# A change to a kernel

A Trainium2 kernel in raw Bass. Each change is traced through the code before it is run; then its result is given, and at the end why.

## The inputs

From the reference program:

~~~python
D_MODEL = 1024
BATCH = 1
SEQ = 256
DEPTH = 1
DEC_BATCH = 8
DEC_SEQ = 1
PAST_LEN = 2048
PAGE_SIZE = 128
N_META = 16
D_POOL = D_MODEL // 2
N_POOL_GROUPS = 4
POOL_GROUP = D_POOL // N_POOL_GROUPS
POOL_WINDOWS = (2, 4, 8, 16)
POOL_BUF = max(POOL_WINDOWS) - 1
D_CONV = D_MODEL // 2
CONV_WIDTH = 3
CONV_BUF = CONV_WIDTH - 1
D_IN_PROJ = D_POOL + 3 * D_CONV + 2 * D_MODEL
N_EXPERTS = 32
TOP_K = 4
D_FF = D_MODEL
SWIGLU_LIMIT = 7.0
SWIGLU_ALPHA = 1.702
MOE_BLOCK = 128
RMS_EPS = 1e-5
kernel_name = 'hybrid_pool_shortconv_moe_step'
_drawn_inputs = setup_inputs
def setup_inputs(seed: int = 0) -> dict:
    key = jax.random.key(seed)
    ks = jax.random.split(key, 24)
    n = jax.random.normal
    f32 = jnp.float32
    return {
        'x_prompt': n(ks[0], (BATCH, SEQ, D_MODEL), f32),
        'x_sample': n(ks[1], (DEC_BATCH, DEC_SEQ, D_MODEL), f32),
        'state_pool': n(ks[2], (DEPTH, DEC_BATCH, POOL_BUF, D_POOL), f32),
        'state_conv': n(ks[3], (DEPTH, DEC_BATCH, CONV_BUF, D_CONV), f32),
        'meta_tokens': n(ks[4], (N_META, D_MODEL), f32),
        'g_mix': 1.0 + 0.01 * n(ks[5], (DEPTH, D_MODEL), f32),
        'w_in': n(ks[6], (DEPTH, D_MODEL, D_IN_PROJ), f32) * D_MODEL ** -0.5,
        'w_pool_grp': n(ks[7], (DEPTH, N_POOL_GROUPS, POOL_GROUP, POOL_GROUP), f32) * POOL_GROUP ** -0.5,
        'pool_scale': 1.0 + 0.02 * n(ks[8], (DEPTH, D_POOL), f32),
        'w_pool_up': n(ks[9], (DEPTH, D_POOL, D_MODEL), f32) * D_POOL ** -0.5,
        'w_conv': n(ks[10], (DEPTH, CONV_WIDTH, D_CONV), f32) * CONV_WIDTH ** -0.5,
        'w_conv_out': n(ks[11], (DEPTH, D_CONV, D_MODEL), f32) * D_CONV ** -0.5,
        'w_o': n(ks[12], (DEPTH, D_MODEL, D_MODEL), f32) * D_MODEL ** -0.5,
        'g_ffn': 1.0 + 0.01 * n(ks[13], (DEPTH, D_MODEL), f32),
        'w_router': n(ks[14], (DEPTH, D_MODEL, N_EXPERTS), f32) * D_MODEL ** -0.5,
        'b_router': 0.01 * n(ks[15], (DEPTH, N_EXPERTS), f32),
        'w_gu': n(ks[16], (DEPTH, N_EXPERTS, D_MODEL, 2 * D_FF), f32) * D_MODEL ** -0.5,
        'b_gu': 0.01 * n(ks[17], (DEPTH, N_EXPERTS, 2 * D_FF), f32),
        'w_down': n(ks[18], (DEPTH, N_EXPERTS, D_FF, D_MODEL), f32) * D_FF ** -0.5,
        'b_down': 0.01 * n(ks[19], (DEPTH, N_EXPERTS, D_MODEL), f32),
        'g_final': 1.0 + 0.01 * n(ks[20], (D_MODEL,), f32),
    }
def setup_inputs(seed=0):
    import zlib
    import numpy as np
    out = dict(_drawn_inputs(seed))
    spreads = {}
    factors = {'b_gu': 8.0, 'b_down': 8.0, 'g_final': 5.868}
    for name, (base, spread) in spreads.items():
        noise = np.random.default_rng([zlib.crc32(name.encode()), seed]).standard_normal(out[name].shape)
        drawn = base * np.exp(spread * noise) if base else spread * noise
        out[name] = __import__('jax').numpy.asarray(drawn.astype(out[name].dtype))
    for name, factor in factors.items():
        out[name] = (out[name] * factor).astype(out[name].dtype)
    return out
~~~

## The kernel

This version passes the check below. Parts that the changes do not touch are left out, as marked.

~~~python
from contextlib import ExitStack
import concourse.bass as bass
from concourse import mybir
ALU = mybir.AluOpType
ACT = mybir.ActivationFunctionType
AXX = mybir.AxisListType.X
F32 = mybir.dt.float32
F32R = mybir.dt.float32r
BF16 = mybir.dt.bfloat16
I32 = mybir.dt.int32
U32 = mybir.dt.uint32
P = 128
D = 1024
KT = D // P
HALF = 512
CH = HALF // P
# ... lines 17 to 19 left out
NT = 3
WINDOWS = (2, 4, 8, 16)
PBUF, CBUF, CW = 15, 2, 3
E, TOPK = 32, 4
SLOTS = 64
ROUNDS = -(-TOK // SLOTS)
# ... lines 26 to 32 left out
LAST_BANKS = (6, 0, 2)
# ... lines 34 to 46 left out
def build(nc, x_prompt, x_sample, state_pool, state_conv, meta_tokens, g_mix, w_in, w_pool_grp, pool_scale,
          w_pool_up, w_conv, w_conv_out, w_o, g_ffn, w_router, b_router, w_gu, b_gu, w_down, b_down, g_final,
          y_prompt, y_sample, new_pool_prompt, new_conv_prompt, new_pool_sample, new_conv_sample):
    with ExitStack() as ctx:
        def sb(name, shape, dt=F32):
            return ctx.enter_context(nc.sbuf_tensor(name, shape, dt))
        def sem(name):
            return ctx.enter_context(nc.semaphore(name))
        with nc.sbuf_tensor("win_low", [P, WIN_SLOTS, 2 * D], F32R) as win_low, \
                nc.sbuf_tensor("win_high", [P, 2, 2 * D], F32R) as win_high, \
# ... lines 57 to 61 left out
                nc.sbuf_tensor("between", [P, 14336 - 10880 - 3 * CH * TOK], F32), \
                nc.sbuf_tensor("pa_high", [P, CH, TOK], F32R) as pa_high, \
                nc.sbuf_tensor("end_of_ring", [P, 8 * 2 * D - 14336 - CH * TOK], F32), \
                nc.sbuf_tensor("h_low", [P, KT, COLS], F32R) as h_low, \
                nc.sbuf_tensor("rest_of_half", [P, CH * D - KT * COLS], F32), \
                nc.sbuf_tensor("pool_low", [P, CH, D], F32R) as pool_low:
            pass
        with nc.sbuf_tensor("first_slots", [P, 4, 2 * D], F32), \
                nc.sbuf_tensor("wo_high_1", [P, KT, HALF], F32R) as wo_high_1, \
                nc.sbuf_tensor("wo_low_1", [P, KT, HALF], F32R) as wo_low_1, \
                nc.sbuf_tensor("second_slots", [P, 7, 2 * D], F32), \
                nc.sbuf_tensor("m_low", [P, KT, PROMPT], F32R) as m_low, \
                nc.sbuf_tensor("wo_low_0", [P, KT, HALF], F32R) as wo_low_0, \
                nc.sbuf_tensor("wo_high_0", [P, KT, HALF], F32R) as wo_high_0:
            pass
        gu_ring = sb("gu_ring", [P, 2 * KT, 2 * D])
        down_ring = sb("down_ring", [P, KT, D])
        Y = sb("Y", [P, NT, D])
        with nc.sbuf_tensor("m_high", [P, 7, HALF], F32R) as m_high:
            pass
        XP = sb("XP", [P, 7, D], BF16)
# ... lines 83 to 86 left out
        slot_no = sb("slot_no", [P, 2 * SLOTS])
        pick = sb("pick", [P, NT, SLOTS], BF16)
        first_scale = sb("first_scale", [P, 1])
        pick_twice = sb("pick_twice", [P, NT, 2 * SLOTS])
        XgT = sb("XgT", [P, KT, SLOTS])
# ... lines 92 to 96 left out
        spread = sb("spread", [P, NT, P], F32R)
        spread_last = sb("spread_last", [P, NT, P], F32R)
        slot_gate = sb("slot_gate", [P, 1])
        slot_gate_last = sb("slot_gate_last", [P, 1])
        actT = sb("actT", [P, CH, 2, SLOTS])
        with nc.sbuf_tensor("rest_high", [P, HALF], F32) as rest_high, \
                nc.sbuf_tensor("rest_low", [P, HALF], F32) as rest_low:
            pass
        tail_rows = rest_high
        y_high = sb("y_high", [P, HALF], F32R)
        y_low = sb("y_low", [P, HALF], F32R)
# ... lines 108 to 112 left out
        PS = ctx.enter_context(nc.psum_tensor("PS", [P, 8, HALF], F32))
        hgu = work[:, 0:1024]
        sig = work[:, 1024:1536]
        act_last = work[:, HALF:2 * HALF].rearrange("p (j h s) -> p j h s", j=CH, h=2)
        poolT = work[:, 0:480].rearrange("p (c b r) -> p c b r", c=CH, r=PBUF)
        convT = work[:, 480:544].rearrange("p (c b r) -> p c b r", c=CH, r=CBUF)
        tails = sb("tails", [P, CH, TAILS])
        u_cols, cv_cols = tails[:, :, 0:PBUF + SAMPLE], tails[:, :, PBUF + SAMPLE:TAILS]
        scr_a = work[:, 1568:1840]
        scr_b = work[:, 1840:2112]
        x2T = work[:, 0:KT * TOK].rearrange("p (k t) -> p k t", t=TOK)
# ... lines 124 to 129 stand in the diff
        bT = low[:, 4480:5536].rearrange("p (k t) -> p k t", t=TOK)
        cvT = low[:, 5536:6656].rearrange("p (k t) -> p k t", t=COLS)
        gatesT = low[:, 6656:10880].rearrange("p (k t) -> p k t", t=TOK)
        pmT = low[:, 10880:11936].rearrange("p (k t) -> p k t", t=TOK)
        paT = low[:, 11936:12992].rearrange("p (k t) -> p k t", t=TOK)
        cbT = low[:, 12992:14048].rearrange("p (k t) -> p k t", t=TOK)
        mT = low[:, 14336:16384].rearrange("p (k t) -> p k t", t=PROMPT)
        bgu_rows = low[:, 6656:6656 + HALF]
# ... lines 138 to 140 left out
        g_mix_row = work[0:1, 0:D]
        one_row = work[0:1, D:D + P]
# ... lines 143 to 147 left out
        samp_second = sb("samp_second", [SAMPLE, HALF], BF16)
        XN1 = low[:, 10880:13952].rearrange("p (t n) -> p t n", t=NT)
        samp_stage = work[0:SAMPLE, 0:D]
# ... lines 151 to 154 left out
        rests = {(2, 0): rest_high[:], (2, 1): rest_low[:],
                 (0, 0): actT[:].rearrange("p j h s -> p (j h s)"), (0, 1): XgT[:].rearrange("p k s -> p (k s)"),
# ... lines 157 to 167 left out
        pick_first = route(1, SLOTS)
# ... lines 169 to 180 left out
        wo_half = [down_ring[:, 0:CH, :].rearrange("p a b -> p (a b)").rearrange("p (k n) -> p k n", k=KT),
                   gu_ring[:, 6:8, :].rearrange("p a b -> p (a b)").rearrange("p (k n) -> p k n", k=KT)]
# ... lines 183 to 187 left out
        pool_up = down_ring[:, CH:2 * CH, :]
        pool_high = by_rows(win_low[:, 4:6, :])
        conv_out, conv_low, conv_high = gu_ring[:, 0:2, :], win_low[:, 0:2, :], win_low[:, 2:4, :]
# ... lines 191 to 273 left out
        beside_landed = sem("beside_landed")
        next_landed = sem("next_landed")
        down_landed = [sem(f"down_landed{h}") for h in range(2)]
        gu_used = sem("gu_used")
        down_used = sem("down_used")
# ... lines 279 to 285 left out
        spread_ready = sem("spread_ready")
        gate_kept = sem("gate_kept")
# ... lines 288 to 296 left out
        sig_ready = sem("sig_ready")
        gu_product = sem("gu_product")
        act_ready = sem("act_ready")
        high_ready = sem("high_ready")
        low_ready = sem("low_ready")
        scattered = sem("scattered")
        added = sem("added")
# ... lines 304 to 309 stand in the diff
                [h[:, :, COLS - SAMPLE:COLS], h[:, :, 0:META]]
        def turned_pieces():
            last = PS[:, 3, 0:KT * (SAMPLE + META)].rearrange("p (k t) -> p k t", k=KT)
            return [PS[:, 4 + q, :].rearrange("p (k t) -> p k t", k=CH) for q in range(4)] + \
                [last[:, :, 0:SAMPLE], last[:, :, SAMPLE:SAMPLE + META]]
        def first_column(n):
            return (0, NEAR, META, NEAR)[n // 4] if n < 16 else META
# ... lines 317 to 324 left out
        def _(sp):
            sp.dma_start(g_mix_row, g_mix).then_inc(gmix_landed, 16)
            sp.dma_start(Y[:, 0, :], x_prompt[0, 0:P, :]).then_inc(x_landed[0], 16)
            def load_rows():
                for c in range(CH):
                    sp.dma_start(bgu_rows[E * c:E * c + E, :], b_gu[0, :, HALF * c:HALF * c + HALF]
# ... lines 331 to 337 left out
            for b in range(NCHUNK // 2):
                if b >= WIN_SLOTS:
                    sp.wait_ge(z_done, 2 * (b - WIN_SLOTS) + 2)
                sp.dma_start(gu_ring[:, b % WIN_SLOTS, :].rearrange("p (k n) -> p k n", k=KT),
# ... lines 342 to 347 left out
            def load_wo(h):
                sp.dma_start(wo_half[h], w_o[0].rearrange("(k p) n -> p k n", p=P)[:, :, HALF * h:HALF * h + HALF]
                             ).then_inc(wo_landed[h], 16)
            def load_first_rows(e, rows, js, signal):
                src = w_down[0, e, 0:HALF, :].rearrange("(p j) n -> p j n", j=CH)
                sp.dma_start(rows, src[:, js, :]).then_inc(signal, 16)
            load_first_rows(0, down_beside[:], slice(0, 2), beside_landed)
            sp.wait_ge(z_done, 28)
            for h in range(2):
                sp.dma_start(half_of(conv_out, h),
                             w_conv_out[0].rearrange("(k p) n -> p k n", p=P)[:, :, HALF * h:HALF * h + HALF]
                             ).then_inc(convout_landed[h], 16)
            sp.wait_ge(z_done, 32)
            def load_row(e, parity, k):
                m, r = divmod(k, 2)
                sp.dma_start(gu_ring[:, KT * parity + k, :],
                             w_gu[0, e, 2 * P * m:2 * P * m + 2 * P, :].rearrange("(p r) n -> p r n", r=2)[:, r, :]
                             ).then_inc(gu_landed[CH * parity + m], 16)
            def load_gu(e, parity, m):
                src = w_gu[0, bass.ds(e, 1), 2 * P * m:2 * P * m + 2 * P, :].rearrange("a (p r) n -> (a p) (r n)", r=2)
                sp.dma_start(gu_ring[:, KT * parity + 2 * m:KT * parity + 2 * m + 2, :].rearrange("p s n -> p (s n)"),
                             src).then_inc(gu_landed[CH * parity + m], 16)
            def load_down(e, h, dynamic):
                rows = slice(HALF * h, HALF * h + HALF)
                src = w_down[0, bass.ds(e, 1), rows, :].rearrange("a (p j) n -> (a p) (j n)", j=CH) \
                    if dynamic else w_down[0, e, rows, :].rearrange("(p j) n -> p (j n)", j=CH)
                sp.dma_start(down_ring[:, CH * h:CH * h + CH, :].rearrange("p j n -> p (j n)"), src
# ... lines 375 to 394 left out
            load_first_rows(0, down_ring[:, 2:4, :], slice(2, 4), down_landed[0])
            load_first_rows(1, down_ring[:, 0:2, :], slice(0, 2), next_landed)
# ... lines 397 to 405 left out
            def item_down(i, e):
                for h in range(2):
                    sp.wait_ge(down_used, 4 * i + (2 * h - 2))
                    load_down(e, h, True)
            def item_gu(i, e, parity, chunks=range(CH)):
                for m in chunks:
                    sp.wait_ge(gu_used, 8 * i + (2 * m - 14))
                    load_gu(e, parity, m)
            for k in range(2):
                sp.wait_ge(gu_used, k + 1)
# ... lines 416 to 418 left out
            sp.wait_ge(down_used, 2)
            load_first_rows(1, down_ring[:, 2:4, :], slice(2, 4), down_landed[0])
            sp.wait_ge(down_used, 4)
# ... lines 422 to 460 left out
            more = sp.value_load(more_sb[0:1, 0:1], min_val=0, max_val=ROUNDS - 1)
# ... lines 462 to 472 left out
            sp.wait_ge(gu_used, more * (8 * E) + 8 * (E - 1))
            for q in range(CH):
                h, j = q // 2, 2 * (q % 2)
                sp.dma_start(down_last[:, 2 * q:2 * q + 2, :],
                             w_down[0, E - 1, HALF * h:HALF * h + HALF, :].rearrange("(p j) n -> p j n", j=CH
                                                                                     )[:, j:j + 2, :]
                             ).then_inc(last_landed[q], 16)
# ... lines 480 to 488 left out
        def _(pool):
# ... lines 490 to 500 left out
            nc.gpsimd.tensor_copy(slot_no[:], scr_a.bitcast(I32)[:, 0:2 * SLOTS]).then_inc(consts, 1)
# ... lines 502 to 504 left out
            nc.gpsimd.tensor_copy(first_chunk(win_high[:, 0, :]), first_chunk(gu_ring[:, 0, :])).then_inc(win_first, 1)
# ... lines 506 to 511 left out
        def _(act):
# ... lines 513 to 520 left out
            for t in range(NT):
# ... lines 522 to 525 left out
                nc.scalar.activation(stat[rows, 2, t:t + 1], stat[rows, 0, t:t + 1], ACT.Sqrt, scale=1.0 / D,
                                     bias=eps[rows, :]).then_inc(rooted, 1)
            def by_chunk(block, half):
                return block.rearrange("p (k n) -> p k n", k=KT)[:, :, P * half:P * half + P]
            def round_half(half):
                act.wait_ge(win_landed[0], 16)
                nc.scalar.activation(by_chunk(win_high[:, 0, :], half), by_chunk(gu_ring[:, 0, :], half),
                                     ACT.Copy).then_inc(win_rounded, 1)
            def round_block(b):
# ... lines 535 to 537 left out
                nc.scalar.activation(win_high[:, b % 2, :], gu_ring[:, b % WIN_SLOTS, :],
                                     ACT.Copy).then_inc(win_rounded, 1)
            def round_up(half):
                act.wait_ge(up_landed, 16)
                nc.scalar.activation(pool_high[:, 2 * half:2 * half + 2, :], pool_up[:, 2 * half:2 * half + 2, :],
                                     ACT.Copy).then_inc(up_rounded, 1)
            def round_convout(half):
                act.wait_ge(convout_landed[half], 16)
                nc.scalar.activation(conv_high[:, half, :], conv_out[:, half, :], ACT.Copy).then_inc(convout_rounded, 1)
            def keep_z(n):
                if n < 12:
                    dst = (uT, cT[:, :, NEAR:COLS], bT)[n // 4]
                    act.wait_ge(z_done, n + 1)
                    nc.scalar.activation(dst[:, n % 4, :], PS[:, n % 4, 0:COLS - first_column(n)],
                                         ACT.Copy).then_inc(z_kept, 1)
# ... lines 553 to 555 left out
            for n, (high, turned) in enumerate(zip(h_pieces(h_high), turned_pieces())):
                act.wait_ge(x_turned, min(n + 1, 5))
                nc.scalar.activation(high, turned, ACT.Copy).then_inc(h_rounded, 1)
# ... lines 559 to 563 left out
            for b in range(NCHUNK // 2):
# ... lines 565 to 570 left out
                if b == 12:
                    round_up(0)
                    act.wait_ge(pa_ready, 4)
                    nc.scalar.activation(pa_high[:], paT, ACT.Copy).then_inc(pa_rounded, 1)
                if b == 13:
                    round_up(1)
                    nc.scalar.activation(cb_high[:], cbT, ACT.Copy).then_inc(cb_rounded, 1)
# ... lines 578 to 586 left out
            def round_wo(h, j):
                act.wait_ge(wo_landed[h], 16)
                nc.scalar.activation(wo_high[h][:, 4 * j:4 * j + 4, :], wo_half[h][:, 4 * j:4 * j + 4, :],
                                     ACT.Copy).then_inc(wo_rounded, 1)
            def round_m(k):
                act.wait_ge(summed, k + 1)
                nc.scalar.activation(m_high_of(k), mT[:, k, :].rearrange("p (t n) -> p t n", t=2),
                                     ACT.Copy).then_inc(m_rounded, 1)
# ... lines 595 to 606 left out
            for q in range(4):
                nc.scalar.activation(samp_stage[:, 256 * q:256 * q + 256], PS[32 * q:32 * q + SAMPLE, 4, 0:256],
                                     ACT.Copy).then_inc(samp_staged, 1)
            def root(n, t, squares):
# ... lines 611 to 613 left out
                nc.scalar.activation(stat[rows, 2, t:t + 1], stat[rows, 0, t:t + 1], ACT.Sqrt, scale=1.0 / D,
                                     bias=eps[rows, :]).then_inc(rooted, 1)
# ... lines 616 to 621 left out
            def half_root(n, t):
                rows = slice(0, P if t < 2 else SAMPLE)
                act.wait_ge(squared, NT + n + 1)
                nc.scalar.activation(stat[rows, 2, t:t + 1], stat[rows, 0, t:t + 1], ACT.Sqrt, scale=1.0 / D,
                                     bias=stat[rows, 1, t:t + 1]).then_inc(rooted, 1)
            def part(n, t, h):
# ... lines 628 to 632 left out
            def next_part(n, t, h):
# ... lines 634 to 636 left out
                nc.scalar.activation(dst, rests[(t, h)][rows, :], ACT.Copy).then_inc(second_part, 1)
            def keep_turned(n, t, h):
                act.wait_ge(x2_turned, n + 1)
                if t < 2:
                    nc.scalar.activation(x2T[:, CH * h:CH * h + CH, P * t:P * t + P],
                                         PS[:, TURN_BANKS[t][h], :].rearrange("p (k t) -> p k t", k=CH),
                                         ACT.Copy).then_inc(x2_kept, 1)
                else:
                    nc.scalar.activation(x2T[:, :, 2 * P:TOK],
                                         PS[:, 4, 0:KT * SAMPLE].rearrange("p (k t) -> p k t", k=KT),
                                         ACT.Copy).then_inc(x2_kept, 1)
# ... lines 648 to 657 left out
            for h in range(2):
                part(h, 2, h)
# ... lines 660 to 663 left out
            part(2, 0, 0)
            part(3, 0, 1)
# ... lines 666 to 679 left out
            for h in range(2):
                part(4 + h, 1, h)
# ... lines 682 to 686 left out
            def back(i, way=spread, gate=slot_gate, bank=4):
                act.wait_ge(spread_turned, i + 1)
                nc.scalar.activation(way[:].rearrange("p t s -> p (t s)"), PS[:, bank, 0:NT * P],
                                     ACT.Copy).then_inc(spread_ready, 1)
                nc.scalar.activation(gate[:], PS[:, bank, NT * P:NT * P + 1], ACT.Copy).then_inc(spread_ready, 1)
            def high(i, gate=slot_gate, bank=4):
                act.wait_ge(down_used, 4 * i + 4)
                act.wait_ge(spread_ready, 2 * i + 2)
                nc.scalar.activation(y_high[:], PS[:, bank, :], ACT.Copy, scale=gate[:]).then_inc(high_ready, 1)
            def sigmoid(i):
                act.wait_ge(g_ready, i + 1)
                nc.scalar.activation(sig, hgu[:, 0:HALF], ACT.Sigmoid, scale=ALPHA).then_inc(sig_ready, 1)
            def keep_gate(i, first, before=0):
                if not first:
                    sigmoid(before)
                act.wait_ge(gu_used, 8 * i + 8)
                if not first:
                    act.wait_ge(act_ready, before + 1)
                nc.scalar.activation(hgu[:, 0:HALF], PS[:, 0, :], ACT.Copy).then_inc(gate_kept, 1)
                if not first:
                    back(before)
            def item(i, before):
                keep_gate(i, False, before)
                high(before)
            act.wait_ge(tails_turned, 1)
            act.wait_ge(third_part, 6)
            nc.scalar.activation(tail_rows[0:TAILS, :], PS[0:TAILS, 3, :], ACT.Copy).then_inc(tails_kept, 1)
# ... lines 714 to 719 left out
            keep_gate(0, True)
            act.wait_ge(gt_turned, 1)
            act.wait_ge(gt_kept, 1)
            for t in range(NT):
                cols = P if t < 2 else SAMPLE
                nc.scalar.activation(GT[t][:, 0:cols], PS[0:E, 4, P * t:P * t + cols], ACT.Copy).then_inc(gt_kept, 1)
            act.wait_ge(stored, 16 * 6)
            item(1, 0)
            act.wait_ge(more_ready, 1)
            more = act.value_load(more_sb[0:1, 0:1], min_val=0, max_val=ROUNDS - 1)
# ... lines 730 to 744 stand in the diff
            mm = nc.tensor.matmul
            pe.wait_ge(gmix_landed, 16)
            pe.wait_ge(dve, 1)
            for h in range(2):
                last = mm(PS[:, h, :], one_row, g_mix_row[:, HALF * h:HALF * h + HALF], start=True, stop=True)
            last.then_inc(gmix_spread, 1)
            pe.wait_ge(consts, 8)
            def warm(n):
                for _ in range(n):
                    mm(PS[:, 2, 0:P], ident[:], ident[:], start=True, stop=True)
# ... lines 755 to 785 left out
            for n in range(NCHUNK):
# ... lines 787 to 792 left out
                w_high, w_low = (part.rearrange("p (k n) -> p k n", k=KT)
                                 for part in (win_high[:, b % 2, :], win_low[:, b % WIN_SLOTS, :]))
                parts = ((w_high, h_high), (w_high, h_low), (w_low, h_high))
                def product(k, part, first, final):
                    w, h = parts[part]
                    return mm(PS[:, n % 4, 0:COLS - lo], w[:, k, P * (n % 2):P * (n % 2) + P], h[:, k, lo:COLS],
                              start=first, stop=final)
                if n < 2:
                    for part in range(3):
                        pe.wait_ge(*((win_rounded if n else win_first, 1), (h_ready, 6), (win_ready, n + 1))[part])
                        if part == 0:
                            pe.wait_ge(h_rounded, 6)
                        for k in range(KT):
                            last = product(k, part, k == 0 and part == 0, k == KT - 1 and part == 2)
                else:
                    pe.wait_ge(win_ready, b + 2)
                    for k in range(KT):
                        for part in range(3):
                            last = product(k, part, k == 0 and part == 0, k == KT - 1 and part == 2)
                last.then_inc(z_done, 1)
                if n == 23:
# ... lines 814 to 816 left out
                    for g in range(CH):
                        mm(PS[:, 4 + g, 0:TOK], grp[:, g, :], pmT[:, g, :], start=True, stop=True
                           ).then_inc(grp_done, 1)
            def branch(n, m, of, weights, values):
                parts = tuple(zip(weights, values))
                for k in range(CH):
                    for part, (w, x) in enumerate(parts):
                        last = mm(PS[:, 4 + n % 4, 0:TOK], of(w, k, m), x[:, k, :],
                                  start=(k == 0 and part == 0), stop=(k == CH - 1 and part == 2))
# ... lines 826 to 896 left out
            for k in range(KT):
                for q in range(4):
                    last = mm(PS[32 * q:32 * q + SAMPLE, 4, 0:256], mT_samp[:, k, :],
# ... lines 900 to 938 left out
            def first_rows(k):
                return PS[:, FIRST_BANKS[k // CH], SLOTS * (k % CH):SLOTS * (k % CH) + SLOTS]
            def gather_parts(k, parts, first, final, rows=None):
                m, q = divmod(k, 2)
                for n, (part, t) in enumerate(parts):
                    last = mm(rows if rows is not None else PS[:, 5, SLOTS * k:SLOTS * k + SLOTS],
                              XP[:, part, 2 * P * m:2 * P * m + 2 * P].rearrange("t (p r) -> t r p", r=2)[:, q, :],
# ... lines 946 to 960 left out
            for k in range(KT):
                last = mm(first_rows(k), by_row(P, 1, k), pick_first, start=False, stop=(k % CH == CH - 1))
# ... lines 963 to 974 left out
            def scatter(t, way=spread, bank=6, bias=False):
                halves = [(h, slice(SLOTS * h, SLOTS * h + SLOTS)) for h in range(2)]
                if bias:
                    for h, _ in halves:
                        mm(PS[:, bank + h, :], GT[t], bdown_rows[t][:, HALF * h:HALF * h + HALF],
                           start=True, stop=False)
                for h, rows in halves:
                    mm(PS[:, bank + h, :], way[rows, t, :], y_high[rows, :], start=not bias, stop=False)
# ... lines 983 to 994 stand in the diff
                    if by_halves and k == CH:
                        pe.wait_ge(xg_ready, 1)
                    if k % 2 == 0:
                        by_row = 16 if k == 0 and u == 0 and two_before is not None else 0
                        pe.wait_ge(gu_landed[CH * u + k // 2], landed + by_row)
                    w = gu_ring[:, KT * u + k, :]
                    for b in range(2):
                        for h in range(2):
                            last = mm(PS[SLOTS * h:SLOTS * h + SLOTS, b, :], XgT[:, k, :],
                                      w[:, D * b + HALF * h:D * b + HALF * h + HALF],
                                      start=(k == 0), stop=(k == KT - 1))
# ... lines 1006 to 1011 stand in the diff
                    nc.tensor.transpose(PS[:, bank, P * t:P * t + P], pick_twice[:, t, :], ident[:])
                for t in range(NT):
# ... lines 1014 to 1025 stand in the diff
                    elif not landed and f % CH == 0:
                        pe.wait_ge(down_landed[f // CH], 16 * i + 16)
                    for h in range(2):
                        last = mm(PS[SLOTS * h:SLOTS * h + SLOTS, bank, :], acts[:, f % 4, f // 4, :],
# ... lines 1030 to 1039 stand in the diff
                for j in range(CH):
                    last = nc.tensor.transpose(PS[:, 2, P * j:P * j + P], by_j[:, 0, j, :], ident[:])
                last.then_inc(gate_turned, 1)
                pe.wait_ge(up_kept, i + 1)
                for j in range(CH):
                    last = nc.tensor.transpose(PS[:, 3, P * j:P * j + P], by_j[:, 1, j, :], ident[:])
                last.then_inc(up_turned, 1)
            def item(i, u, landed, before=None, two_before=None, bias=None):
                gate_up(i, u, landed, two_before, bias)
                if before is not None:
                    way_back(before)
                pe.wait_ge(pick_ready, i + 2)
                gather()
                if before is not None:
                    down(before, beside=(type(before) is int and before == 0))
                turn(i)
            gate_up(0, 0, 32, None)
# ... lines 1057 to 1061 left out
            item(1, 1, 32, 0)
            pe.wait_ge(next_landed, 16)
            pe.wait_ge(more_ready, 1)
            more = pe.value_load(more_sb[0:1, 0:1], min_val=0, max_val=ROUNDS - 1)
            with pe.Fori(0, more * (E // 2) + (E // 2 - 3)) as pair:
                item(2 * pair + 2, 0, 16 * pair + 48, 2 * pair + 1, 2 * pair)
                item(2 * pair + 3, 1, 16 * pair + 48, 2 * pair + 2, 2 * pair + 1)
            def from_end(n):
                return more * E + (E - n)
            last, before, two_before = from_end(1), from_end(2), from_end(3)
            landed = more * (8 * E) + (8 * E + 16)
            pe.wait_ge(gt_kept, NT + 1)
            pe.wait_ge(late_landed, 80)
# ... lines 1075 to 1091 stand in the diff
            count = [0]
            def step(ins):
                count[0] += 1
                ins.then_inc(dve, 1)
                v.wait_ge(dve, count[0])
            def mark(ins):
                count[0] += 1
# ... lines 1099 to 1104 left out
            nc.vector.memset(done_mark[:], 0.0).then_inc(added, 1)
# ... lines 1106 to 1118 left out
            for t in range(NT):
                rows = slice(0, P if t < 2 else SAMPLE + META)
# ... lines 1121 to 1124 left out
                stt(XN1[rows, t, :], Y[rows, t, :], stat[rows, 3, t:t + 1], g_mix_all[rows, :], ALU.mult,
                    ALU.mult).then_inc(normed, 1)
            def by_chunk(block, half):
                return block.rearrange("p (k n) -> p k n", k=KT)[:, :, P * half:P * half + P]
            def low_half(half):
                v.wait_ge(win_rounded if half else win_first, 1)
                tt(by_chunk(win_low[:, 0, :], half), by_chunk(gu_ring[:, 0, :], half),
                   by_chunk(win_high[:, 0, :], half).bitcast(F32), ALU.subtract).then_inc(win_ready, 1)
            def low_block(b):
                v.wait_ge(win_rounded, b + 1)
                tt(win_low[:, b % WIN_SLOTS, :], gu_ring[:, b % WIN_SLOTS, :],
                   win_high[:, b % 2, :].bitcast(F32), ALU.subtract).then_inc(win_ready, 1)
            for n, (turned, high, rest) in enumerate(zip(turned_pieces(), h_pieces(h_high), h_pieces(h_low))):
                v.wait_ge(h_rounded, n + 1 if n < 4 else 6)
                tt(rest, turned, high.bitcast(F32), ALU.subtract).then_inc(h_ready, 1)
# ... lines 1140 to 1142 left out
            def up_rest(half):
                v.wait_ge(up_rounded, half + 1)
                rows = slice(2 * half, 2 * half + 2)
# ... lines 1146 to 1152 left out
            def pooling(g, w):
# ... lines 1154 to 1159 left out
                step(stt(pmT[:, g, 0:PROMPT], src[:, META:end], 1.0 / w, uT[:, g, META:end], ALU.mult,
# ... lines 1161 to 1163 left out
                stt(pmT[:, g, PROMPT:TOK], scr_a[:, 0:SAMPLE], 1.0 / w, uT[:, g, end:COLS], ALU.mult,
                    ALU.subtract).then_inc(pm_ready, 1)
                v.wait_ge(pm_ready, g + 1)
            def gated_value(c):
                v.wait_ge(z_done, 13 + c)
                tt(cvT[:, c, NEAR:COLS], PS[:, c, 0:COLS - NEAR], cT[:, c, NEAR:COLS], ALU.mult).then_inc(cv_done, 1)
            def convolution(c):
# ... lines 1171 to 1174 left out
                mark(ts(acc, cv[:, META - 2:end - 2], tap[0], None, ALU.mult))
                step(ts(accs, convT[:, c, :, 0], tap[0], None, ALU.mult))
                mark(stt(acc, cv[:, META - 1:end - 1], tap[1], acc, ALU.mult, ALU.add))
                step(stt(accs, convT[:, c, :, 1], tap[1], accs, ALU.mult, ALU.add))
                mark(stt(acc, cv[:, META:end], tap[2], acc, ALU.mult, ALU.add))
                step(stt(accs, cv[:, end:COLS], tap[2], accs, ALU.mult, ALU.add))
                tt(cbT[:, c, :], scr_a[:, 0:TOK], bT[:, c, :], ALU.mult).then_inc(cb_ready, 1)
# ... lines 1182 to 1214 left out
            for m in range(KT):
                v.wait_ge(pooled, m + 1)
                tt(gatesT[:, m, :], PS[:, 4 + m % 4, 0:TOK], gatesT[:, m, :], ALU.mult).then_inc(gated, 1)
# ... lines 1218 to 1237 left out
            tt(wr[:], wr[:], g_ffn_cols.unsqueeze(2).to_broadcast([P, KT, E]), ALU.mult).then_inc(wr_ready, 1)
# ... lines 1239 to 1253 left out
            def half_mean(n, t):
                rows = slice(0, P if t < 2 else SAMPLE)
                v.wait_ge(squared, NT + (1, 3, 4)[n])
                ts(stat[rows, 1, t:t + 1], stat[rows, 0, t:t + 1], 1.0 / D, EPS, ALU.mult, ALU.add).then_inc(meaned, 1)
# ... lines 1258 to 1338 left out
            tt(first_scale[:], mask_small[:, 1, 0:1], stat[:, 3, 1:2], ALU.mult).then_inc(scale_ready, 1)
            v.wait_ge(scale_ready, 1)
            v.wait_ge(ranks, 3)
            stt(pick_first, slot_no[:, 0:SLOTS], PS[:, RANK_BANKS[1], E:E + 1],
                first_scale[:].to_broadcast([P, SLOTS]), ALU.is_equal, ALU.mult).then_inc(pick_ready, 1)
            def keep_gathered(count):
                v.wait_ge(gathered, count)
                tt(XgT[:], PS[:, 5, :].rearrange("p (k s) -> p k s", k=KT),
                   g_ffn_cols.unsqueeze(2).to_broadcast([P, KT, SLOTS]), ALU.mult).then_inc(xg_ready, 1)
# ... lines 1348 to 1350 left out
            for h, (wait, signal) in enumerate(((first_gathered, first_half_ready), (gathered, xg_ready))):
                ks = slice(CH * h, CH * h + CH)
                v.wait_ge(wait, 1)
                tt(XgT[:, ks, :], PS[:, FIRST_BANKS[h], 0:CH * SLOTS].rearrange("p (k s) -> p k s", k=CH),
                   g_ffn_cols[:, ks].unsqueeze(2).to_broadcast([P, CH, SLOTS]), ALU.mult).then_inc(signal, 1)
# ... lines 1356 to 1361 left out
            def make_pick(i):
# ... lines 1363 to 1365 left out
                tt(pick[:], slot_no[:, 0:SLOTS].unsqueeze(1).to_broadcast([P, NT, SLOTS]),
                   cur[:].unsqueeze(2).to_broadcast([P, NT, SLOTS]), ALU.is_equal).then_inc(pick_ready, 1)
            def make_twice(i):
                nc.vector.tensor_copy(cur_back[:], of_expert(i)).then_inc(back_ready, 1)
                v.wait_ge(back_ready, 2 * i + 1)
                ts(of_expert(i)[:, 0:NT], cur_back[:, 0:NT], -1.0 * SLOTS, None, ALU.add).then_inc(back_ready, 1)
                v.wait_ge(back_ready, 2 * i + 2)
                tt(pick_twice[:], slot_no[:].unsqueeze(1).to_broadcast([P, NT, 2 * SLOTS]),
                   cur_back[:, 0:NT].unsqueeze(2).to_broadcast([P, NT, 2 * SLOTS]), ALU.is_equal
                   ).then_inc(twice_ready, 1)
# ... lines 1376 to 1379 left out
            step(tt(ex, ex, mask_small[:], ALU.mult))
            step(nc.vector.tensor_reduce(exs, ex, AXX, ALU.add))
            step(ts(exs, exs, 0.5, None, ALU.max))
            step(nc.vector.reciprocal(exs, exs))
            tt(G, ex, exs.unsqueeze(2).to_broadcast([P, NT, E]), ALU.mult).then_inc(mask_ready, 1)
            v.wait_ge(mask_ready, 4)
            for t in range(NT):
                rows = slice(0, P if t < 2 else SAMPLE)
# ... lines 1388 to 1396 left out
            more = v.value_load(more_sb[0:1, 0:1], min_val=0, max_val=ROUNDS - 1)
            def add_rows(i, t, bank=6):
                rows = slice(0, P if t < 2 else SAMPLE)
                v.wait_ge(scattered, 3 * i + (t + 1))
                tt(Y[rows, t, :].rearrange("p (h n) -> p h n", h=2), PS[rows, bank:bank + 2, :],
                   Y[rows, t, :].rearrange("p (h n) -> p h n", h=2), ALU.add).then_inc(added, 1)
            gate, up = hgu[:, 0:HALF], hgu[:, HALF:2 * HALF]
            def biased(b, e):
                bias = bias_gu[:, e, b, :, :].rearrange("p j h -> p (j h)") if type(e) is int else \
                    bias_gu[:, bass.ds(e, 1), b, :, :].rearrange("p a j h -> p (a j h)")
                tt(hgu[:, HALF * b:HALF * b + HALF].rearrange("p (c s) -> p c s", s=SLOTS),
                   PS[:, 2 + b, :].rearrange("p (c s) -> p c s", s=SLOTS),
                   bias.unsqueeze(2).to_broadcast([P, 8, SLOTS]), ALU.add).then_inc((g_biased, u_biased)[b], 1)
            def swiglu(i, e, acts=actT[:]):
                v.wait_ge(gate_turned, i + 1)
                v.wait_ge(up_turned, i + 1)
                biased(0, e)
                v.wait_ge(g_biased, i + 1)
                ts(gate, gate, LIMIT, None, ALU.min).then_inc(g_ready, 1)
                biased(1, e)
                v.wait_ge(u_biased, i + 1)
                ts(up, up, LIMIT, -LIMIT, ALU.min, ALU.max).then_inc(u_ready, 1)
                v.wait_ge(u_ready, i + 1)
                v.wait_ge(g_ready, i + 1)
                stt(up, up, 1.0, gate, ALU.add, ALU.mult).then_inc(gu_product, 1)
                v.wait_ge(gu_product, i + 1)
                v.wait_ge(sig_ready, i + 1)
                tt(acts.rearrange("p j h s -> p (j h s)"), up, sig, ALU.mult).then_inc(act_ready, 1)
            def low_part(i, gate=slot_gate, bank=4):
                v.wait_ge(high_ready, i + 1)
                stt(y_low[:], PS[:, bank, :], gate[:], y_high[:].bitcast(F32), ALU.mult,
                    ALU.subtract).then_inc(low_ready, 1)
            def keep_up(i, before=None):
                v.wait_ge(gu_used, 8 * i + 8)
                if before is not None:
                    v.wait_ge(act_ready, before + 1)
                nc.vector.tensor_copy(up, PS[:, 1, :]).then_inc(up_kept, 1)
            def item(i, after, before=None, e_before=0, two_before=None):
                if before is not None:
                    swiglu(before, e_before)
                if two_before is not None:
                    for t in range(NT):
                        add_rows(two_before, t)
                if before is not None:
                    make_twice(before)
                if after is not None and (type(after) is not int or after > 1):
                    make_pick(after)
                keep_up(i, before)
                if after is not None:
                    keep_gathered(after + 1)
                if after is not None and before is not None:
                    low_part(before)
            item(0, 1)
            item(1, 2, 0)
# ... lines 1451 to 1466 stand in the diff
                v.wait_ge(rooted, 2 * NT + t + 1)
                nc.vector.reciprocal(stat[rows, 3, t:t + 1], stat[rows, 2, t:t + 1]).then_inc(normed, 1)
                v.wait_ge(normed, 2 * NT + t + 1)
                stt(Y[rows, t, :], Y[rows, t, :], stat[rows, 3, t:t + 1], g_fin_all[rows, :], ALU.mult,
                    ALU.mult).then_inc(fin, 1)
_INS = ['x_prompt', 'x_sample', 'state_pool', 'state_conv', 'meta_tokens', 'g_mix', 'w_in', 'w_pool_grp', 'pool_scale',
        'w_pool_up', 'w_conv', 'w_conv_out', 'w_o', 'g_ffn', 'w_router', 'b_router', 'w_gu', 'b_gu', 'w_down', 'b_down',
        'g_final']
_OUTS = [((1, PROMPT, D), 'float32'), ((SAMPLE, 1, D), 'float32'), ((1, 1, PBUF, HALF), 'float32'),
         ((1, 1, CBUF, HALF), 'float32'), ((1, SAMPLE, PBUF, HALF), 'float32'), ((1, SAMPLE, CBUF, HALF), 'float32')]
# ... lines 1477 to 1493 left out
~~~

## The check

Each version is built for the chip and then run in the instruction-level simulator with its race detector on. The run must end, and the outputs must be finite and agree with the reference within bounds. A version can fail by a data race, a semaphore race, a deadlock, NaN or inf, wrong values, a read of memory that it has not written, or a refusal by the build. The simulator fills memory that was never written with NaN and refuses most reads of bytes that still belong to an earlier tile.

## Change 1, to the kernel above

~~~diff
--- before.py
+++ after.py
@@ -124,6 +124,7 @@
         down_last = gu_ring[:, 0:4, :].rearrange("p s (k n) -> p (s k) n", k=2)
         down_beside = sb("down_beside", [P, 2, D])
         g_fin_all = gu_ring[:, 4, 0:D]
+        y_last = gu_ring[:, 4, D:D + HALF]
         low = gu_ring[:, KT:2 * KT, :].rearrange("p k n -> p (k n)")
         uT = low[:, 2240:3360].rearrange("p (k t) -> p k t", t=COLS)
         cT = low[:, 3360:4480].rearrange("p (k t) -> p k t", t=COLS)
@@ -304,6 +305,7 @@
         last_landed = [sem(f"last_landed{q}") for q in range(CH)]
         gfin_landed = sem("gfin_landed")
         fin = sem("fin")
+        last_kept = sem("last_kept")
         block = ctx.enter_context(nc.Block())
         def h_pieces(h):
             return [h[:, 4 * q:4 * q + 4, META + P * t:META + P * t + P] for t in range(2) for q in range(2)] + \
@@ -730,15 +732,21 @@
             with act.Fori(0, more * E + (E - 3)) as m:
                 item(m + 2, m + 1)
             last, before = more * E + (E - 1), more * E + (E - 2)
-            keep_gate(last, False, before)
+            sigmoid(before)
+            back(before, spread_last, slot_gate_last)
+            act.wait_ge(scattered, more * (3 * E) + 3 * (E - 2))
+            back(last, spread, slot_gate, 5)
+            act.wait_ge(gu_used, more * (8 * E) + 8 * E)
+            act.wait_ge(act_ready, before + 1)
+            nc.scalar.activation(hgu[:, 0:HALF], PS[:, 0, :], ACT.Copy).then_inc(gate_kept, 1)
             sigmoid(last)
             nc.scalar.preload_act_table(ACT.Sqrt)
-            back(last, spread_last, slot_gate_last, 5)
-            high(before)
-            act.wait_ge(scattered, more * (3 * E) + 3 * (E - 1))
-            high(last, slot_gate_last, 5)
+            high(before, slot_gate_last)
+            act.wait_ge(down_used, more * (4 * E) + 4 * E)
+            nc.scalar.activation(y_last[:, 0:HALF // 2], PS[:, 5, 0:HALF // 2], ACT.Copy, scale=slot_gate[:]
+                                 ).then_inc(last_kept, 1)
             for t in range(NT):
-                act.wait_ge(added, more * (3 * E) + (3 * (E - 1) + t + 2))
+                act.wait_ge(added, more * (3 * E) + (3 * (E - 2) + t + 2))
                 root(t, t, gu_ring[0:P if t < 2 else SAMPLE, 5 + t, 0:D])
         @block.tensor
         def _(pe):
@@ -983,12 +991,23 @@
                 for h, rows in halves:
                     last = mm(PS[:, bank + h, :], way[rows, t, :], y_low[rows, :], start=False, stop=True)
                 last.then_inc(scattered, 1)
+            def scatter_before_last(t):
+                for part, start in ((y_high, True), (y_low, False)):
+                    for h in range(2):
+                        rows = slice(SLOTS * h, SLOTS * h + SLOTS)
+                        mm(PS[:, LAST_BANKS[t] + h, :], spread_last[rows, t, :], part[rows, :], start=start, stop=False)
+            def scatter_last(t):
+                for h in range(2):
+                    rows = slice(SLOTS * h, SLOTS * h + SLOTS)
+                    last = mm(PS[:, LAST_BANKS[t] + h, :], spread[rows, t, :].bitcast(F32), y_last[rows, :],
+                              start=False, stop=True)
+                last.then_inc(scattered, 1)
             def scatter_item(i, t, bias=False):
                 if t == 0:
                     pe.wait_ge(low_ready, i + 1)
                 pe.wait_ge(added, 3 * i + (t + 1))
                 scatter(t, bias=bias)
-            def gate_up(i, u, landed, two_before, bias=None):
+            def gate_up(i, u, landed, two_before, bias=None, between=()):
                 by_halves = type(i) is int and i == 0
                 pe.wait_ge(*((first_half_ready, 1) if by_halves else (xg_ready, i + 1)))
                 for k in range(KT):
@@ -1006,6 +1025,8 @@
                     last.then_inc(gu_used, 1)
                     if two_before is not None and k in (2, 4, 6):
                         scatter_item(two_before, k // 2 - 1, bias == k // 2 - 1)
+                    if between and k in (3, 5):
+                        way_back(*between[k // 2 - 1])
             def way_back(i, bank=4):
                 pe.wait_ge(twice_ready, i + 1)
                 for t in range(NT):
@@ -1014,12 +1035,13 @@
                     last = mm(PS[:, bank, NT * P:NT * P + 1], pick_twice[:, t, :], cur_back[:, NT + t:NT + t + 1],
                               start=(t == 0), stop=(t == NT - 1))
                 last.then_inc(spread_turned, 1)
-            def down(i, weights=down_ring, landed=None, bank=4, before=None, acts=actT[:], beside=False):
-                pe.wait_ge(spread_ready, 2 * i + 2)
-                pe.wait_ge(act_ready, i + 1)
-                if beside:
-                    pe.wait_ge(beside_landed, 16)
-                for f in range(KT):
+            def down(i, weights=down_ring, landed=None, bank=4, acts=actT[:], beside=False, fs=range(KT)):
+                if fs[0] == 0:
+                    pe.wait_ge(spread_ready, 2 * i + 2)
+                    pe.wait_ge(act_ready, i + 1)
+                    if beside:
+                        pe.wait_ge(beside_landed, 16)
+                for f in fs:
                     rows = down_beside if beside and f < 2 else weights
                     if landed and f % 2 == 0:
                         pe.wait_ge(landed[f // 2], 16)
@@ -1030,10 +1052,6 @@
                                   rows[:, f, HALF * h:HALF * h + HALF], start=(f == 0), stop=(f == KT - 1))
                     if f % 2:
                         last.then_inc(down_used, 1)
-                    if before is not None and f in (1, 3, 5):
-                        if f == 1:
-                            pe.wait_ge(low_ready, before + 1)
-                        scatter(f // 2, spread, LAST_BANKS[f // 2])
             def turn(i):
                 pe.wait_ge(gate_kept, i + 1)
                 by_j = hgu.rearrange("s (b p j) -> s b j p", b=2, j=CH)
@@ -1075,17 +1093,20 @@
             item(from_end(4), 0, more * (8 * E) + 8 * E, from_end(5), from_end(6), bias=0)
             item(two_before, 1, more * (8 * E) + 8 * E, from_end(4), from_end(5), bias=1)
             item(before, 0, landed, two_before, from_end(4), bias=2)
-            gate_up(last, 1, landed, two_before)
-            way_back(before)
+            gate_up(last, 1, landed, two_before, between=((before,), (last, 5)))
+            down(before, fs=range(0, CH))
             turn(last)
-            down(before)
-            way_back(last, 5)
+            down(before, fs=range(CH, KT))
             pe.wait_ge(added, more * (3 * E) + (3 * (E - 3) + 4))
-            down(last, down_last, last_landed, 5, before, act_last)
-            pe.wait_ge(low_ready, last + 1)
+            pe.wait_ge(low_ready, before + 1)
+            scatter_before_last(0)
+            down(last, down_last, last_landed, 5, act_last, fs=range(0, 2))
+            scatter_before_last(1)
+            down(last, down_last, last_landed, 5, act_last, fs=range(2, KT))
+            scatter_before_last(2)
+            pe.wait_ge(last_kept, 2)
             for t in range(NT):
-                pe.wait_ge(added, more * (3 * E) + (3 * (E - 2) + t + 2))
-                scatter(t, spread_last, LAST_BANKS[t])
+                scatter_last(t)
         @block.vector
         def _(v):
             tt, ts, stt = nc.vector.tensor_tensor, nc.vector.tensor_scalar, nc.vector.scalar_tensor_tensor
@@ -1451,16 +1472,20 @@
             with v.Fori(0, more * E + (E - 3)) as m:
                 item(m + 2, m + 3, m + 1, (m + 1) % E, m)
             last, before, two_before = more * E + (E - 1), more * E + (E - 2), more * E + (E - 3)
-            item(last, None, before, E - 2, two_before)
+            swiglu(before, E - 2)
+            make_twice(before)
+            add_rows(two_before, 0)
             v.wait_ge(spread_turned, before + 1)
             make_twice(last)
+            for t in range(1, NT):
+                add_rows(two_before, t)
+            keep_up(last, before)
             swiglu(last, E - 1, act_last)
-            low_part(before)
+            low_part(before, slot_gate_last)
+            v.wait_ge(down_used, more * (4 * E) + 4 * E)
+            ts(y_last[:, HALF // 2:HALF], PS[:, 5, HALF // 2:HALF], slot_gate[:], None, ALU.mult).then_inc(last_kept, 1)
             for t in range(NT):
                 add_rows(before, t, LAST_BANKS[t])
-            low_part(last, slot_gate_last, 5)
-            for t in range(NT):
-                add_rows(last, t, LAST_BANKS[t])
             v.wait_ge(gfin_landed, 16)
             for t in range(NT):
                 rows = slice(0, P if t < 2 else SAMPLE)
~~~

### Trace

1. The hunks in order.
   - `y_last` names columns D to D+HALF of `gu_ring` slot 4, F32.
   - `last_kept` is a new semaphore.
   - ACT tail: `back(before)` goes into `spread_last`/`slot_gate_last`, `back(last)` into `spread`/`slot_gate` from bank 5. The gate copy is written out, `high` runs only for `before`, and a scaled copy of half of bank 5 goes into `y_last`. The `added` waits drop by 3.
   - PE helpers: `scatter_before_last`, `scatter_last`, `between` in `gate_up`, `fs` in `down` instead of `before`.
   - PE tail: split `down` calls, one combined scatter per tile into `LAST_BANKS` (6, 0, 2).
   - DVE tail: the item is unrolled, the second half of `y_last` is written by `ts`, and there is one set of `add_rows`.

2. Memory of `y_last`. `g_fin_all` takes columns 0:1024 of slot 4 and `y_last` takes 1024:1536, so they do not meet. `down_last` takes slots 0 to 3, and the squares go to `gu_ring[..., 5 + t, 0:D]`, slots 5 to 7. Slot 4 was last read by `gate_up(before)`, parity 0. Both writers wait for `down_used` 4E, which PE raises after that gate_up. ACT writes columns 0:256 and DVE writes 256:512, and `pe.wait_ge(last_kept, 2)` needs both. The bytes are covered.

3. Does the interleaving in `gate_up(last)` stall? Take more = 0 and E = 32: last 31, before 30, two_before 29.
   - k=2: `scatter_item(29, 0)` waits low_ready 30 and added 88. The last loop trip m = 28 performs `low_part(29)` and the adds of item 28, giving added 1 + 3*29 = 88. Met.
   - k=3: `way_back(30)` waits twice_ready 31. DVE does `swiglu(30)` and then `make_twice(30)`; the sigmoid it needs is first in the ACT tail. Met.
   - k=4: added 89 comes from `add_rows(two_before, 0)`, which DVE performs before its spread_turned wait.
   - k=5: `way_back(31, 5)` waits twice_ready 32. DVE's `v.wait_ge(spread_turned, before + 1)` is met by k=3, then `make_twice(last)` runs.
   - k=6: added 90 comes from `add_rows(two_before, 1)`, next on DVE.
   No cycle appears.

4. `way_back` banks. Bank 4 held y of item 29; its ACT and DVE reads end before low_ready 30, which k=2 waits for. Bank 5 held gathered rows, whose read ended at xg_ready 32, awaited at the head of `gate_up`. DVE rewrites `pick_twice` only after spread_turned 31. All three close.

5. Is `spread` overwritten while still used? ACT waits `scattered` 3*30 = 90, the number reached by item 29's third scatter at k=6. That scatter followed low_ready 30, so the old `slot_gate` reads are over as well. `spread_last` goes with `slot_gate_last`; `high(before, slot_gate_last)` waits spread_ready 62 and `low_part(before, slot_gate_last)` follows high_ready 31. y_high's old readers ended with scattered 90.

6. Gate copy and turn. ACT waits gu_used 256 and act_ready 31, the same two conditions as `keep_gate`. DVE's `keep_up(last, before)` waits the same. PE runs `down(before, fs=range(0, CH))`, which needs spread_ready 62 and act_ready 31; ACT's two back calls need only spread_turned 31 and 32 and scattered 90, all raised inside gate_up. `turn(last)` then waits gate_kept 32 and up_kept 32. Nothing here waits on a later step.

7. The split `down`. For `before`, fs 0..3 gives two increments and 4..7 gives two, with f=4 waiting down_landed[1]. For `last`, fs 0..1 and then 2..7 give four, reaching 128 = 4E. Start at f == 0 and stop at f == 7 remain. The bank-4 and bank-5 groups are left open while matmuls go to other banks, which does not touch their bits: the Trainium skill's PSUM page says a first matmul clears bits over its own bank and written quadrants.

8. The combined groups.
   - Banks 6, 7: PE waits added 91 = 1 + 90, so item 29's third add is over.
   - Banks 0, 1: the gate and up copies were awaited in `turn(last)`.
   - Banks 2, 3: `swiglu(last)` read them, and act_ready 32 was awaited in the first `down(last)`.
   In each bank the high part of h=0 opens with start over 128 output rows, the low part adds, and `scatter_last` adds with stop. h selects slot rows and the bank, as in `scatter`: bank+h receives output half h from slots 64h onward. The F32 `spread` bitcast against F32 `y_last` is an ordinary matmul pair.

9. Tail counts. `scattered` for before reaches 91, 92, 93, and `add_rows(before, t)` waits 3*30 + t + 1, exactly those. `added` becomes 92, 93, 94; ACT waits 3*30 + t + 2 = 92, 93, 94. The root follows the last add of each tile.

10. Readers of bank 5 at the end. ACT has

    `act.wait_ge(down_used, more * (4 * E) + 4 * E)` and then an activation from `PS[:, 5, 0:HALF // 2]`.

    DVE has

    `v.wait_ge(down_used, more * (4 * E) + 4 * E)` and then `ts(..., PS[:, 5, HALF // 2:HALF], slot_gate[:], ...)`.

    The write of bank 5 and the write of `slot_gate` are ordered before both: PE's `down(last)` waited spread_ready 64. Is anything ordering the two reads against each other? Each only increments `last_kept`, which PE alone awaits. ACT does not wait on DVE, nor DVE on ACT, after down_used 128.

11. Do disjoint columns separate them? One bank is 512 fp32, so columns 0:256 and 256:512 are the same bank 5, and both instructions span all 128 partitions, hence every quadrant. The Trainium skill's PSUM page lists ScalarE read with VectorE read of one bank and quadrant as a collision, including disjoint columns, with wrong data for the readers. Both engines are released by the same increment; their earlier work, `high(before)` and `low_part(before)`, needed only down_used 124, so both can be parked there and start together.

12. Contrast with neighbouring reads: `high` and `low_part` read bank 4 in turn, since low_part waits high_ready. The h pieces in bank 3 are likewise held by `h_rounded, n + 1 if n < 4 else 6`, which keeps DVE off that bank until ACT has finished both pieces. The new pair has no such line.

13. Weighing: deadlock, counts, buffer reuse and the accumulation groups all close. The open place is bank 5, read by two engines with nothing between them, and the shared release makes overlap likely on any schedule. The expected first failure is a PSUM bank conflict between ACT's and DVE's halves of `y_last`.

Verdict before the run: it fails with a data race (chance of passing: 12 in 100).

### Result

The version failed with a data race.

~~~text
PsumBankConflict: PSUM bank conflict (core 0): Activation READ(PS) and the earlier DVE READ(PS) both use PSUM bank 5, partitions 0-31, and nothing orders them: the earlier instruction is DVE instruction #760 and engine Activation is only synchronized with DVE instructions through #759.
Prior Instruction I-4599 : DVE TensorScalarPtr wait:S[down_used]>=R[DVE_tmp_4596] out=[dt.float32@gu_ring_set+9472:[[32768, 128], [1, 256]]] in=[dt.float32@PS_set+2816:[[4096, 128], [1, 256]], dt.float32@slot_gate_set:[[1, 128], [1, 1]]] op0=AluOpType.mult reverse0=False op1=AluOpType.bypass reverse1=False apply_transpose=False is_tensor_scalar_addr=False is_scalar_tensor_tensor=False is_tensor_tensor_scan=False negate_second_output=False  update:S[last_kept]++1
Current Instruction I-1084 : ACT Activation wait:S[down_used]>=R[Activation_tmp_1081] out=[dt.float32@gu_ring_set+9216:[[32768, 128], [1, 256]]] in=[dt.float32@PS_set+2560:[[4096, 128], [1, 256]], 0, dt.float32@slot_gate_set:[[1, 128], [1, 1]], 0] func=ActivationFunctionType.Copy  update:S[last_kept]++1
~~~

## Trying a fix

Steps 10 and 11 found this fault: the message's bank 5 pair is DVE TensorScalarPtr (#760) and the ACT Activation, both waiting only on `down_used`. A repair can order one read after the other; DVE can wait for ACT's existing `last_kept` increment.

~~~diff
--- before.py
+++ after.py
@@ -1484,4 +1484,5 @@
             low_part(before, slot_gate_last)
             v.wait_ge(down_used, more * (4 * E) + 4 * E)
+            v.wait_ge(last_kept, 1)
             ts(y_last[:, HALF // 2:HALF], PS[:, 5, HALF // 2:HALF], slot_gate[:], None, ALU.mult).then_inc(last_kept, 1)
             for t in range(NT):
~~~

ACT alone can raise `last_kept` to 1, since DVE's own increment follows the new wait, so DVE reads bank 5 only after ACT's read completes. PE still needs 2. ACT waits for nothing later on DVE before its increment, so no cycle arises. What remains is a second fault in the reordered tail that the first conflict hid; steps 3 to 9 close on the printed counts. Chance of passing: 88 in 100.

The patched version passed the check.

The run confirms that ordering DVE's read of bank 5 after ACT's removes the conflict, and that the reordered tail passes behind it; the patched version was not run on a chip. The patch cures the fault. It gives up the overlap of the two reads and keeps both halves of `y_last`. DVE's own `down_used` wait is now implied by `last_kept` 1. ACT could have waited for DVE instead.

## Why change 1 failed

The rule comes from the message and the Trainium skill's PSUM page: two engines may not touch one bank and quadrant unordered, reads against reads included. Before the change, `high(last, slot_gate_last, 5)` and `low_part(last, slot_gate_last, 5)` read bank 5 in turn, held by `v.wait_ge(high_ready, i + 1)`. By the same page a chip would be harmed: overlapping reads raise `PSUM_COLLISION` and mostly return wrong data (not run).

The trace in hindsight. The trace's forecast was right. Steps 10 and 11 decided it, and step 12 rightly set the pair against `low_part`, which waits for `high_ready`.

Step 8 has two false phrases. The first is "In each bank the high part of h=0 opens with start": `scatter_before_last` writes `LAST_BANKS[t] + h`, so h=0 opens banks 6, 0 and 2, and h=1 opens 7, 1 and 3. The second is "from slots 64h onward": `down` fills partitions 64h to 64h+63 from the same 64 slots of `acts` for both values of h, so 64h counts partitions and not slots. Its finding stands.

With more = 0 the recounted numbers hold: low_ready 30, added 88 to 94, scattered 90 to 93, spread_ready 62 and 64. The failing run settles only the conflict. The pass of the patched version, which keeps every other line of the tail, supports the closed doubts on deadlock and `y_last`.

To carry over. When a change splits one PSUM bank's evacuation between ScalarE and VectorE by columns, look for a wait between the two reads: a shared wait on the producer orders neither against the other.
